# A change to a kernel

A Trainium2 kernel in raw Bass. Each change is traced through the code before it is run; then its result is given, and at the end why.

## The inputs

From the reference program:

~~~python
D_MODEL = 1024
BATCH = 1
SEQ = 256
DEPTH = 2
EPS = 1e-5
HEAD_DIM = 64
SSD_HEADS = 8
SSD_WIDTH = SSD_HEADS * HEAD_DIM
SSD_GROUPS = 2
SSD_STATE = 128
SSD_CHUNK = 128
CONV_K = 4
XBC_WIDTH = SSD_WIDTH + 2 * SSD_GROUPS * SSD_STATE
MOBA_HEADS = 4
MOBA_WIDTH = MOBA_HEADS * HEAD_DIM
MOBA_BLOCK = 256
MOBA_TOPK = 3
MOBA_QBLOCK = 64
SWA_HEADS = 4
SWA_KV_HEADS = 2
SWA_WIDTH = SWA_HEADS * HEAD_DIM
SWA_KV_WIDTH = SWA_KV_HEADS * HEAD_DIM
SWA_WINDOW = 128
SWA_BLOCK = 128
MIX_WIDTH = SSD_WIDTH + MOBA_WIDTH + SWA_WIDTH
N_IN = SSD_WIDTH + XBC_WIDTH + SSD_HEADS + 3 * MOBA_WIDTH + SWA_WIDTH + 2 * SWA_KV_WIDTH
PEER_HEADS = 8
PEER_TOPK = 16
PEER_NKEYS = 128
PEER_EXPERTS = PEER_NKEYS * PEER_NKEYS
PEER_DKEY = 256
PEER_HALF = PEER_DKEY // 2
PEER_CHUNK = 128
NSA_HEADS = 8
NSA_HEAD_DIM = 64
NSA_KV_HEADS = 2
NSA_GROUP = NSA_HEADS // NSA_KV_HEADS
NSA_WIDTH = NSA_HEADS * NSA_HEAD_DIM
KV_WIDTH = NSA_KV_HEADS * NSA_HEAD_DIM
CMP_LEN = 32
CMP_STRIDE = 16
def setup_inputs(seed=0):
    out = dict(first_inputs(seed))
    for name, value in second_inputs(seed + 1).items():
        if name != "x":
            out[name + "_2"] = value
    return out
def setup_inputs(seed=0):
    import zlib
    import numpy as np
    out = dict(_drawn_inputs(seed))
    spreads = {}
    factors = {'norm2_g': 2.884,
     'conv_b': 4.935,
     'ssd_norm_g': 3.953,
     'moba_norm_g': 4.514,
     'swa_sinks': 3.444,
     'swa_norm_g': 4.372,
     'ffn1_pre_g_2': 2.911,
     'ffn1_post_g_2': 3.714,
     'nsa_out_g_2': 3.427,
     'ret_gn_g_2': 6.096,
     'mix_post_g_2': 3.098,
     'xa_pre_g_2': 3.483,
     'xa_post_g_2': 3.343,
     'ffn2_pre_g_2': 5.3,
     'ffn2_post_g_2': 7.359}
    for name, (base, spread) in spreads.items():
        noise = np.random.default_rng([zlib.crc32(name.encode()), seed]).standard_normal(out[name].shape)
        drawn = base * np.exp(spread * noise) if base else spread * noise
        out[name] = __import__('jax').numpy.asarray(drawn.astype(out[name].dtype))
    for name, factor in factors.items():
        out[name] = (out[name] * factor).astype(out[name].dtype)
    return out
~~~

## The kernel

This version passes the check below. Parts that the changes do not touch are left out, as marked.

~~~python
from contextlib import ExitStack
import concourse.bass as bass
import numpy as np
from concourse import mybir
F32 = mybir.dt.float32
F32R = mybir.dt.float32r
U32 = mybir.dt.uint32
ALU = mybir.AluOpType
ACT = mybir.ActivationFunctionType
AX = mybir.AxisListType
P = 128
DEPTH = 2
D = 1024
T = 256
TT = T // P
KC = D // P
# ... lines 17 to 22 left out
LOWEST = -3.0e38
# ... lines 24 to 39 left out
C_ID, C_STRICT, C_KEEP, C_CAUS, C_BAND, C_IOTA, C_END = np.cumsum([0, 128, 128, 384, 256, 384, 128]).tolist()
# ... lines 41 to 44 left out
K2 = dict(zip(["f1", "mix", "xa", "mem", "f2", "pe", "w2", "end"], np.cumsum([0, 8, 8, 8, 8, 8, 32, 256]).tolist()))
# ... lines 46 to 56 left out
    def fill(self, name, n, bank=None, times=1):
# ... lines 58 to 95 left out
    for hf in range(2):
# ... lines 97 to 146 left out
class At:
# ... lines 148 to 151 left out
    def bank(self, name, i=0):
        return self.ps[:, self.plan.fills[name, i][0], :]
# ... lines 154 to 156 left out
    def free(self, name, i=0, it=0):
        b, n = self._use(name, i, it)
        return self.be[b], n + 1
    def filled(self, name, i=0, it=0):
        b, n = self._use(name, i, it)
        return self.bf[b], n + 1
# ... lines 163 to 165 left out
    def fill_sem(self, name, i=0):
        return self.bf[self.plan.fills[name, i][0]]
# ... lines 168 to 180 left out
    def used_sem(self, name, i):
        return self.tu[self.plan.tiles[name, i] % RING]
# ... lines 183 to 186 left out
class Parted:
# ... lines 188 to 196 left out
    def split_free(self, r):
        return self._used[r % 2], 2 * self.turn + (r // 2 + 1)
    def used_sem(self, r):
        return self._used[r % 2]
# ... lines 201 to 208 left out
def two_mixers_and_peer_then_nsa_retention_memory(nc, a, out):
    first = plan_first()
    mid = Plan([DEPTH * c for c in first.count], 0)
# ... lines 212 to 215 left out
    with ctx:
        def sb(name, n, dt=F32):
            return ctx.enter_context(nc.sbuf_tensor(name, [P, n], dt))
        def sem(name):
            return ctx.enter_context(nc.semaphore(name))
# ... lines 221 to 227 left out
        mod = sb("mod", 6 * D)
# ... lines 229 to 232 left out
        hT = ctx.enter_context(nc.sbuf_tensor("hT", [P, KC, T], F32))
        cst = sb("cst", C_END)
        rowp = sb("rowp", R1["end"])
        colp = sb("colp", K2["end"])
# ... lines 237 to 247 left out
        def S(name):
            if name not in signals:
                signals[name] = sem(name)
            return signals[name]
        def at(plan, l):
            return At(plan, l, banks_filled, banks_emptied, tiles_landed, tiles_used, ps, ring)
# ... lines 254 to 257 left out
        def part(plan, l, name, i, after=0):
            n = plan.parts[name, i] + after
            return parted(l * plan.turns + (plan.turn_base + n // 4)), n % 4
        ident = cst[:, C_ID:C_ID + P]
# ... lines 262 to 313 left out
        hT_up = parts_at("hT_upper", [P, KC, T], hT_at)
# ... lines 315 to 321 left out
        hT2 = hT_up, parts_at("hT2_lower", [P, KC, T], work_at + 4 * 12288)
# ... lines 323 to 335 left out
        gr = view(work, 6144, 1024, "p (a n) -> p a n", a=TT)
# ... lines 337 to 358 left out
        SS, RR, RS = st[:, 0:8], st[:, 8:16], st[:, 16:24]
# ... lines 360 to 370 left out
        def _(sp):
# ... lines 372 to 374 left out
            def experts_over(e, slot):
# ... lines 376 to 378 left out
                elif slot < RING:
                    sp.wait_ge(*e.split_free(0))
                    sp.wait_ge(*e.split_free(1))
                sp.sem_inc(S("held"), 1)
# ... lines 383 to 388 left out
            with sp.Fori(0, DEPTH) as l:
# ... lines 390 to 396 left out
                sp.sem_inc(S("held"), 1)
# ... lines 398 to 412 left out
        def _(g):
            for b in range(8):
                g.sem_inc(banks_emptied[b], 1)
            for s in range(RING):
                g.sem_inc(tiles_used[s], 1)
            g.sem_inc(S("first_done"), 1)
            g.sem_inc(S("second_done"), 1)
            for r in range(4):
                g.sem_inc(raw_parted[r], 1)
            for s in range(2):
                g.sem_inc(parts_used[s], 1)
# ... lines 424 to 427 left out
            with g.Fori(0, DEPTH) as l:
# ... lines 429 to 431 left out
                for hf in range(2):
                    with g.Fori(0, GROUPS // 2) as it:
                        for b in range(2):
                            g.wait_ge(S("marked"), l * 64 + it * 2 + (32 * hf + b + 1))
# ... lines 436 to 440 left out
                    with g.Fori(0, TURNS) as it:
                        e = experts(l, hf, it)
                        lower_turn(e)
            with g.Fori(0, DEPTH * second.turns) as it:
                lower_turn(parted(it + second.turn_base))
# ... lines 446 to 459 stand in the diff
                e_, r = part(k.plan, l, name, i)
                pe.wait_ge(*e_.parted(r))
                pe.wait_ge(*k.free(name, i))
# ... lines 463 to 468 left out
                m.then_inc(k.fill_sem(name, i), 1)
                pe.drain().then_inc(e_.used_sem(r), 1)
            def parts_by_token(k, l, name, tile, fill, tiles=2, chunks=KC, cols=NBLK, src=hT2):
                for t in range(TT):
                    pe.wait_ge(*k.free(name, fill + t))
                for i in range(tiles):
# ... lines 475 to 477 left out
                    for t in range(TT):
# ... lines 479 to 484 left out
                        if i == tiles - 1:
                            m.then_inc(k.fill_sem(name, fill + t), 1)
                    if i == tiles - 1:
                        pe.drain().then_inc(e_.used_sem(r), 1)
                    else:
                        m.then_inc(e_.used_sem(r), 1)
            def scores(k, name, i, q, kt):
                pe.wait_ge(*k.free(name, i))
                b = k.bank(name, i)
                mm(b[:, 0:P], q[:, 0:P], kt[:, 0:P], start=True, stop=True, skip_group_check=True)
                mm(b[:, P:3 * P], q[:, P:T], kt, start=True, stop=True, skip_group_check=True)\
                    .then_inc(k.fill_sem(name, i), 1)
            def turn(k, name, i, src):
                pe.wait_ge(*k.free(name, i))
                for j in range(3):
                    m = nc.tensor.transpose(k.bank(name, i)[:, j * P:(j + 1) * P], src[:, j * P:(j + 1) * P], ident)
                m.then_inc(k.fill_sem(name, i), 1)
# ... lines 502 to 507 left out
            with pe.Fori(0, DEPTH) as l:
                k = at(first, l)
                for i in range(12):
                    pe.wait_ge(*k.landed("ada", i))
                    pe.wait_ge(*k.free("ada", i))
# ... lines 513 to 516 left out
                    if i == 0:
                        pe.wait_ge(S("mod_bias"), l * 16 + 16)
                        pe.sem_inc(S("held"), 1)
                    mm(k.bank("ada", i), ones[0:1, :], ada_bias[:, i * NBLK:(i + 1) * NBLK], start=False, stop=False)
                    pe.wait_ge(S("ada_acc"), l * 12 + (i + 1))
# ... lines 522 to 529 stand in the diff
                for i in range(2, 10):
                    parts_by_feature(k, l, "win", i, src=hT1)
# ... lines 532 to 543 left out
                for t in range(TT):
                    pe.wait_ge(*k.free("xs", t))
# ... lines 546 to 548 left out
                    m.then_inc(k.fill_sem("xs", t), 1)
                for g_ in range(2):
                    pe.wait_ge(*k.free("cb", g_))
# ... lines 552 to 554 left out
                    mm(b[:, T:3 * P], conv[:, 4 + g_, P:T], conv[:, 6 + g_, P:T], start=True, stop=True,
                       skip_group_check=True).then_inc(k.fill_sem("cb", g_), 1)
# ... lines 557 to 559 left out
                pe.wait_ge(*k.free("mO"))
# ... lines 561 to 567 left out
                m.then_inc(k.fill_sem("mO"), 1)
# ... lines 569 to 571 left out
                pe.wait_ge(*k.free("sO"))
# ... lines 573 to 578 left out
                m.then_inc(k.fill_sem("sO"), 1)
                def seg(i):
                    name, j = ("seg01", i) if i < 2 else ("seg", i - 2)
                    pe.wait_ge(S("seg_in"), l * SSD_H + (i + 1))
                    pe.wait_ge(*k.free(name, j))
# ... lines 584 to 586 left out
                    mm(b[:, T:3 * P], Aseg[:, i % 2, P:2 * P], tri, start=True, stop=True, skip_group_check=True)\
                        .then_inc(k.fill_sem(name, j), 1)
# ... lines 589 to 595 left out
                pe.wait_ge(*k.free("y", 0))
                pe.wait_ge(*k.free("y", 1))
                for i in range(SSD_H):
                    ssd_y(i)
                    if i + 2 < SSD_H:
# ... lines 601 to 614 stand in the diff
                    parts_by_feature(k, l, "wq", i, src=hT1)
                for i in range(8):
                    pe.wait_ge(*k.emptied("wq", i))
                for i in range(8):
                    t, hp = i // 4, i % 4
                    pe.wait_ge(*k.free("s", i))
                    for j in range(4):
                        c = 4 * hp + j
                        key = colp[:, K1["k1" if j % 2 == 0 else "k2"]:][:, 0:P]
                        m = mm(k.bank("s", i)[:, j * P:(j + 1) * P], qT[:, c, t * P:(t + 1) * P], key,
                               start=True, stop=True, skip_group_check=True)
                    m.then_inc(k.fill_sem("s", i), 1)
                pe.wait_ge(S("chosen"), l + 1)
                for i in range(2):
                    pe.wait_ge(*k.free("eT", i))
# ... lines 630 to 632 left out
                    m.then_inc(k.fill_sem("eT", i), 1)
                for hf in range(2):
                    with pe.Fori(0, GROUPS // 2) as it:
                        for b in range(2):
                            pe.wait_ge(S("hotA"), l * 64 + it * 2 + (32 * hf + b + 1))
                            pe.wait_ge(S("hotB"), l * 64 + it * 2 + (32 * hf + b + 1))
                            for j in range(2):
                                pe.wait_ge(*k.free(f"G{hf}", 2 * b + j, it))
# ... lines 641 to 645 left out
                                m.then_inc(k.fill_sem(f"G{hf}", 2 * b + j), 1)
                    if hf == 0:
                        for i in range(4):
                            pe.wait_ge(*k.free("acc", i))
                            mm(k.bank("acc", i), zeros, cst[:, 0:NBLK], start=True, stop=False,
                               skip_group_check=True)
                    with pe.Fori(0, TURNS) as it:
                        x_ = experts(l, hf, it)
                        for u in range(2):
                            pe.wait_ge(*x_.parted(u))
                            pe.wait_ge(*k.free(f"U{hf}", u, it))
                            for e in range(2):
                                for p_, (w, src) in enumerate(three_passes(hT1)):
                                    w = w[:, u, :].rearrange("p (c n) -> p c n", c=KC)
                                    for c in range(KC):
                                        m = mm(k.bank(f"U{hf}", u)[:, e * T:(e + 1) * T],
                                               w[:, c, e * P:(e + 1) * P], src[:, c, :],
# ... lines 663 to 669 stand in the diff
                            for w, src in three_passes((hid_up, hid_lo)):
                                w = w[:, u, :].rearrange("p (c n) -> p c n", c=2)
                                for c in range(2):
                                    for t in range(TT):
                                        for dh in range(2):
# ... lines 675 to 691 stand in the diff
                        parts_by_feature(k, l, f + "gu", i)
                    for i in range(FC - 8, FC):
                        pe.wait_ge(*k.emptied(f + "gu", i))
# ... lines 695 to 702 stand in the diff
                    parts_by_feature(k, l, "nin", i)
                parts_by_token(k, l, "nin", 10, 10)
# ... lines 705 to 707 left out
                pe.wait_ge(*k.free("hid"))
                for i in range(4):
# ... lines 710 to 718 left out
                    if i == 3:
                        m.then_inc(k.fill_sem("hid"), 1)
                        pe.drain().then_inc(e_.used_sem(r), 1)
                    else:
                        m.then_inc(e_.used_sem(r), 1)
                pe.wait_ge(*k.free("hidT"))
                pe.wait_ge(*k.emptied("hid"))
                pe.sem_inc(S("held"), 1)
# ... lines 727 to 729 left out
                m.then_inc(k.fill_sem("hidT"), 1)
                pe.wait_ge(*k.free("kc"))
# ... lines 732 to 742 left out
                m.then_inc(k.fill_sem("kc"), 1)
                pe.wait_ge(*k.free("cS"))
# ... lines 745 to 755 left out
                m.then_inc(k.fill_sem("cS"), 1)
# ... lines 757 to 762 left out
                def all_values(name, exp_signal, c0):
# ... lines 764 to 766 left out
                    pe.wait_ge(*k.free(name + "O", 0))
                    pe.wait_ge(*k.free(name + "O", 1))
# ... lines 769 to 774 left out
                    pe.drain().then_inc(k.fill_sem(name + "O", 0), 1)
                    pe.drain().then_inc(k.fill_sem(name + "O", 1), 1)
                all_scores("wS", 2)
                pe.wait_ge(S("cprob"), l + 1)
                pe.wait_ge(*k.free("cPT"))
                for j in range(4):
                    m = nc.tensor.transpose(k.bank("cPT")[:, j * P:(j + 1) * P], cPad[:, j * P:(j + 1) * P], ident)
                m.then_inc(k.fill_sem("cPT"), 1)
                pe.wait_ge(*k.emptied("cPT"))
                for t in range(TT):
                    pe.wait_ge(*k.free("cO", t))
# ... lines 786 to 789 left out
                    m.then_inc(k.fill_sem("cO", t), 1)
                all_values("w", "wexp", 2 * HD)
                all_scores("lS", 0)
                for i in range(RH):
                    pe.wait_ge(*k.free("rS", i))
                    b = k.bank("rS", i)
                    mm(b[:, 0:T], kr[:, i, 0:P], qr[:, i, :], start=True, stop=True, skip_group_check=True)
                    mm(b[:, T:3 * P], kr[:, i, P:T], qr[:, i, P:T], start=True, stop=True, skip_group_check=True)\
                        .then_inc(k.fill_sem("rS", i), 1)
                all_values("l", "lexp", 0)
                pe.wait_ge(*k.free("rO", 0))
                pe.wait_ge(*k.free("rO", 1))
                for i in range(RH):
                    pe.wait_ge(*k.emptied("rS", i))
                    c = slice(i * P, (i + 1) * P)
# ... lines 805 to 818 stand in the diff
                for i in (0, 2):
                    parts_by_token(k, l, "xv", i, i, src=memT2)
                for i in range(4):
                    pe.wait_ge(*k.emptied("xT", i))
# ... lines 823 to 827 left out
                for i in range(XH):
                    pe.wait_ge(*k.emptied("xq", i))
                    pe.wait_ge(*k.free("xS", i))
# ... lines 831 to 834 left out
                    m.then_inc(k.fill_sem("xS", i), 1)
                for i in range(XH):
                    pe.wait_ge(S("xprob"), l * XH + (i + 1))
                    pe.wait_ge(*k.free("xPT", i))
# ... lines 839 to 841 left out
                    m.then_inc(k.fill_sem("xPT", i), 1)
                for i in range(XH):
                    pe.wait_ge(*k.emptied("xPT", i))
                    pe.wait_ge(*k.free("xO", i))
# ... lines 846 to 851 left out
                    m.then_inc(k.fill_sem("xO", i), 1)
# ... lines 853 to 858 left out
        def _(act):
            f = nc.scalar.activation
            def root(tag, value):
                act.wait_ge(S(tag + "_inv_var"), value)
                f(RS, RR, ACT.Sqrt).then_inc(S(tag + "_rstd"), 1)
            def take(k, name, i, dst, func=ACT.Copy, src=None, **kw):
                act.wait_ge(*k.filled(name, i))
                f(dst, k.bank(name, i) if src is None else src, func, **kw).then_inc(k.empty_sem(name, i), 1)
            def softmax_exp(buf, heads, neg, total, ready, value, done):
                act.wait_ge(S(ready), value)
                for i in range(heads):
                    for t in range(TT):
                        s = buf[:, i, 0:P] if t == 0 else buf[:, i, P:3 * P]
# ... lines 872 to 880 stand in the diff
                    if plan.parts[name, i] + 2 < len(plan.parts):
                        upper_part(*part(plan, l, name, i, after=2))
            def upper_tokens(k, name, signal):
                for i in range(4):
                    act.wait_ge(*k.filled(name, i))
                    f(hT_up[:, 2 * i:2 * i + 2, :].rearrange("p c t -> p (c t)"), k.bank(name, i), ACT.Copy)\
                        .then_inc(S(signal), 1)
# ... lines 888 to 892 left out
            with act.Fori(0, DEPTH) as l:
# ... lines 894 to 925 left out
                f(stat(72, 16), stat(56, 16), ACT.Exp, scale=-1.0).then_inc(S("sp_exp"), 1)
# ... lines 927 to 952 left out
                for hf in range(2):
                    if hf == 1:
                        act.wait_ge(S("gated"), l * 64 + 32)
                    with act.Fori(0, GROUPS // 2) as it:
                        for b in range(4):
                            act.wait_ge(*k.filled(f"G{hf}", b, it))
                            f(G[:, bass.ds(it * 16 + 4 * b, 4), :],
                              k.bank(f"G{hf}", b).rearrange("p (t a i) -> p t a i", t=4, a=2)[:, :, 0, :],
                              ACT.Copy).then_inc(S("gates_up"), 1)
# ... lines 962 to 968 stand in the diff
                                f(gact[:, u, :, :], k.bank(f"U{hf}", u), ACT.Gelu).then_inc(k.empty_sem(f"U{hf}", u), 1)
            act.wait_ge(S("first_done"), DEPTH + 1)
            act.dma_start(h[:, :, :], a["mem"][0].rearrange("(a p) n -> p a n", a=TT)).then_inc(S("mem_in"), 16)
            act.dma_start(mod[:, 0:D], a["final_g"].rearrange("(o n) -> o n", o=1).broadcast_to([P, D]))\
# ... lines 973 to 976 left out
            act.dma_start(mod[:, R2["end"]:R2["end"] + 484], a["const2"][:, C2["cbias"]:C2["ret"]])\
                .then_inc(S("const2_in"), 16)
            root("mid", 1)
            root("mid", 2)
            k = at(mid, 0)
            for i in (1, 3):
                take(k, "mT", i, memnT[:, 2 * i:2 * i + 2, :])
            with act.Fori(0, DEPTH) as l:
# ... lines 985 to 990 stand in the diff
                act.wait_ge(S("mid_done"), 1)
                act.dma_start(mod[:, 0:R2["end"]], a["row2"][bass.ds(l, 1), :].broadcast_to([P, R2["end"]]))\
                    .then_inc(S("par2_in"), 16)
                act.dma_start(colp[:, 0:K2["end"]], a["col2"][bass.ds(l, 1)].rearrange("o p n -> p (o n)"))\
# ... lines 995 to 1000 stand in the diff
                        if i >= 4:
# ... lines 1002 to 1008 left out
                        take(k, name + "d", i, h[:, i % 2, (i // 2) * NBLK:(i // 2 + 1) * NBLK])
# ... lines 1010 to 1015 stand in the diff
                ahead("nin", 2, 2)
# ... lines 1017 to 1022 left out
                for t in range(TT):
                    take(k, "nin", 12 + t, gr[:, t, :], ACT.Silu)
                ahead("nin", 14, 2)
                for t in range(TT):
                    act.wait_ge(*k.filled("nin", 14 + t))
# ... lines 1028 to 1031 left out
                act.wait_ge(*k.filled("hid"))
# ... lines 1033 to 1039 left out
                for i in range(NSA_H):
                    if i == 0:
                        act.wait_ge(*k.filled("wO", 1))
# ... lines 1043 to 1045 left out
                upper_tokens(k, "oT", "upper2")
                for i in range(4):
                    if i % 2 == 0:
                        ahead("nout", i, 2)
# ... lines 1050 to 1055 stand in the diff
                for i in range(4):
                    if i % 2 == 0:
                        ahead("xv", i, 2)
                    take(k, "xv", i, vx[:, i % 2, (i // 2) * NBLK:(i // 2 + 1) * NBLK])
                for i in range(4):
                    ahead("xq", i)
                    take(k, "xq", i, qx[:, 2 * i:2 * i + 2, :], scale=(2 * P) ** -0.5)
# ... lines 1063 to 1079 left out
        def _(v):
# ... lines 1081 to 1084 left out
            def rstd(tag, value, eps):
# ... lines 1086 to 1089 left out
                v.wait_ge(S(tag + "_rstd"), value)
            def take(k, name, i, dst, src=None, scale=1.0):
                v.wait_ge(*k.filled(name, i))
                v.tensor_scalar(dst, k.bank(name, i) if src is None else src, scale, None, ALU.mult)\
                    .then_inc(k.empty_sem(name, i), 1)
            def masked_max(k, name, i, bias, buf, heads, top):
                v.wait_ge(*k.filled(name, i))
                v.sem_inc(S("held"), 1)
                for t in range(TT):
                    c = slice(0, P) if t == 0 else slice(P, 3 * P)
                    j = top + t * heads + i
                    m = v.tensor_tensor_reduce(out=buf[:, i, c], in0=k.bank(name, i)[:, c], in1=bias[:, c],
                                               scale=1.0, scalar=LOWEST, op0=ALU.add, op1=ALU.max,
# ... lines 1103 to 1111 left out
            def lower_tokens(k, name, lower_, signal, before):
                for i in range(4):
                    v.wait_ge(S(signal), before + (i + 1))
# ... lines 1115 to 1122 left out
            with v.Fori(0, DEPTH) as l:
# ... lines 1124 to 1126 left out
                def normed(g0, value):
                    mean_squares([(x[:, t, :], h[:, t, :]) for t in range(TT)], [D] * TT)
                    rstd("one", value, EPS1)
                    for t in range(TT):
                        v.scalar_tensor_tensor(out=h[:, t, :], in0=x[:, t, :], scalar=RS[:, t:t + 1],
                                               in1=rowp[:, g0:g0 + D], op0=ALU.mult, op1=ALU.mult)
                    v.drain()
                def modulated(shift, signal):
                    for t in range(TT):
                        v.scalar_tensor_tensor(out=h[:, t, :], in0=mod[:, shift + D:shift + 2 * D], scalar=1.0,
# ... lines 1137 to 1144 stand in the diff
                        v.wait_ge(S("x_in"), 16)
                        v.sem_inc(S("held"), 1)
# ... lines 1147 to 1149 left out
                    acc = mod[:, i * NBLK:(i + 1) * NBLK]
# ... lines 1151 to 1197 left out
                v.tensor_scalar(y, u, 1.0, None, ALU.add).then_inc(S("sp_one"), 1)
# ... lines 1199 to 1228 left out
                for t in range(TT):
                    v.wait_ge(*k.filled("xs", t))
# ... lines 1231 to 1237 left out
                for g_ in range(2):
                    v.wait_ge(*k.filled("cb", g_))
                    v.tensor_tensor(cbm[:, g_, :], k.bank("cb", g_)[:, 0:384], keep, ALU.mult)\
                        .then_inc(k.empty_sem("cb", g_), 1)
                def seg_in(i):
                    if i >= 2:
                        v.wait_ge(*k.filled("seg01" if i < 4 else "seg", i - 2 if i < 4 else i - 4))
# ... lines 1245 to 1258 left out
                for name, c0, rc in (("mO", 512, 232), ("sO", 768, 240)):
                    v.wait_ge(*k.filled(name))
# ... lines 1261 to 1273 left out
                for t in range(TT):
                    v.wait_ge(*k.filled("y", t))
# ... lines 1276 to 1285 left out
                for j, (t, c0, n, _) in enumerate(parts[2:]):
                    v.tensor_tensor_reduce(out=tmpA[:, j // 2, (j % 2) * 256:(j % 2 + 1) * 256],
                                           in0=h[:, t, c0:c0 + n], in1=h[:, t, c0:c0 + n], scale=1.0 / n, scalar=0.0,
                                           op0=ALU.mult, op1=ALU.add, accum_out=SS[:, 2 + j:3 + j])
                rstd("one", l * 3 + 2, EPS1)
# ... lines 1291 to 1297 stand in the diff
                        if name == "wout" and i % 2 == 0:
                            ahead("wout", i, 2)
# ... lines 1300 to 1302 left out
                        v.wait_ge(*k.filled(name, i))
                        v.tensor_tensor(tmpA[:, i % 2, :], k.bank(name, i), mod[:, gate0:][:, c], ALU.mult)\
# ... lines 1305 to 1319 left out
                v.sem_inc(S("held"), 1)
# ... lines 1321 to 1373 left out
                for hf in range(2):
                    if hf == 1:
                        for r in range(2):
                            v.wait_ge(*experts(l, 1, 0).split_free(r))
                        v.sem_inc(S("held"), 1)
                    def spread(it, b):
                        v.wait_ge(*k.filled(f"G{hf}", 2 * b + 1, it - 1))
# ... lines 1381 to 1385 left out
                    def collect(it, b):
                        for j in range(2):
                            v.wait_ge(S("gates_up"), l * 128 + it * 4 + (64 * hf + 2 * b + j + 1))
                            both = k.bank(f"G{hf}", 2 * b + j).rearrange("p (t a i) -> p t a i", t=4, a=2)
                            g_ = G[:, bass.ds(it * 16 + (8 * b + 4 * j), 4), :]
                            v.tensor_tensor(g_, g_, both[:, :, 1, :], ALU.add)\
                                .then_inc(k.empty_sem(f"G{hf}", 2 * b + j), 1)
# ... lines 1393 to 1401 left out
                    with v.Fori(0, TURNS) as it:
                        e = experts(l, hf, it)
                        for r in range(4):
                            v.wait_ge(*e.upper(r))
                            lower_part(v, r, slice(0, PART // 2))
                            if r >= 2:
                                u = r - 2
                                v.wait_ge(*k.emptied(f"U{hf}", u, it))
# ... lines 1410 to 1420 left out
            mean_squares([(x[:, t, :], scr[:, 2048 + t * D:2048 + (t + 1) * D]) for t in range(TT)], [D] * TT)
            rstd("mid", 1, EPS1)
            for t in range(TT):
                v.scalar_tensor_tensor(out=x[:, t, :], in0=x[:, t, :], scalar=RS[:, t:t + 1], in1=mod[:, 0:D],
                                       op0=ALU.mult, op1=ALU.mult)
            v.drain()
# ... lines 1427 to 1434 stand in the diff
            for i in (1, 3):
                v.wait_ge(*k.emptied("mT", i))
# ... lines 1437 to 1440 left out
            with v.Fori(0, DEPTH) as l:
                k = at(second, l)
# ... lines 1443 to 1445 left out
                    lower_of(*part(second, l, "f1gu", n))
                def pre_norm(value, n):
# ... lines 1448 to 1463 stand in the diff
                                                       scalar=colp[:, g0 + c:g0 + c + 1],
                                                       in1=hT2[0][:, c, :].bitcast(F32), op0=ALU.mult,
                                                       op1=ALU.subtract)
                        m.then_inc(k.empty_sem(name, i), 1)
                def post_norm(name, value, g0, factor):
                    for i in range(4):
                        v.wait_ge(*k.emptied(name, i))
                    mean_squares([(h[:, t, :], scr[:, 2048 + t * D:2048 + (t + 1) * D]) for t in range(TT)], [D] * TT)
                    rstd("two", value, EPS2)
                    for t in range(TT):
                        v.scalar_tensor_tensor(out=h[:, t, :], in0=h[:, t, :], scalar=RS[:, t:t + 1],
                                               in1=mod[:, g0:g0 + D], op0=ALU.mult, op1=ALU.mult)
                    v.drain()
                    for t in range(TT):
                        v.scalar_tensor_tensor(out=x[:, t, :], in0=h[:, t, :], scalar=factor, in1=x[:, t, :],
                                               op0=ALU.mult, op1=ALU.add)
# ... lines 1480 to 1486 stand in the diff
                        v.wait_ge(*k.filled(name + "gu", i + 1))
                        gate_, up_ = sgate[:, i // 2 % 2, :], k.bank(name + "gu", i + 1)
# ... lines 1489 to 1495 left out
                    post_norm(name + "d", l * 10 + (r + 1), R2[name], 0.5)
# ... lines 1497 to 1503 stand in the diff
                    ahead("nin", i)
                    v.wait_ge(*k.filled("nin", i))
# ... lines 1506 to 1529 left out
                v.wait_ge(*k.filled("hidT"))
# ... lines 1531 to 1537 left out
                v.wait_ge(*k.filled("kc"))
# ... lines 1539 to 1547 left out
                v.wait_ge(*k.filled("cS"))
                v.tensor_tensor(cS, k.bank("cS")[:, 0:240], cb3, ALU.add).then_inc(k.empty_sem("cS"), 1)
# ... lines 1550 to 1564 left out
                def maxima(name, top, signal):
# ... lines 1566 to 1568 left out
                    v.tensor_scalar(stat(top + 16, 16), stat(top, 16), -1.0, None, ALU.mult).then_inc(S(signal), 1)
# ... lines 1570 to 1575 left out
                def combine(name, br):
                    for t in range(TT):
                        v.wait_ge(*k.filled(name, t))
# ... lines 1579 to 1590 left out
                v.wait_ge(*k.filled("cO", 1))
# ... lines 1592 to 1597 left out
                v.wait_ge(*k.filled("wPT", NSA_H - 1))
                combine("wO", 2)
                maxima("lS", 72, "lmax")
                for i in range(RH):
                    v.wait_ge(*k.filled("rS", i))
# ... lines 1603 to 1615 left out
                for t in range(TT):
                    v.wait_ge(*k.filled("rO", t))
                    v.tensor_copy(h[:, t, 512:D], k.bank("rO", t)).then_inc(k.empty_sem("rO", t), 1)
# ... lines 1619 to 1637 left out
                for t in range(TT):
                    v.tensor_tensor(ro[t], ro[t], column(RS[:, 4 * t:4 * t + 4], P), ALU.mult)
                v.drain()
                for t in range(TT):
                    v.tensor_tensor(h[:, t, 512:D], h[:, t, 512:D], mod[:, R2["ret"]:R2["ret"] + 512], ALU.mult)
# ... lines 1643 to 1650 stand in the diff
                pre_norm(l * 10 + 7, 2)
                for c in range(KC):
                    v.tensor_scalar(memT2[0][:, c, :], memnT[:, c, :], colp[:, K2["mem"] + c:K2["mem"] + c + 1], None,
                                    ALU.mult)
                v.drain()
                for c in range(KC):
                    m = v.scalar_tensor_tensor(out=memT2[1][:, c, :], in0=memnT[:, c, :],
# ... lines 1658 to 1664 stand in the diff
                    v.wait_ge(*k.filled("xS", i))
                    v.tensor_reduce(stat(264 + 2 * i, 2), k.bank("xS", i).rearrange("p (t n) -> p t n", t=TT), AX.X,
# ... lines 1667 to 1735 left out
def kernel(**inputs):
# ... lines 1737 to 1741 left out
    for l in range(DEPTH):
# ... lines 1743 to 1761 left out
        q, kc, vc, ks, vs, kw, vw, ga, qr, kr, vr, gr = np.split(w, np.cumsum([512] + [128] * 6 + [24] + [512] * 3), 1)
# ... lines 1763 to 1789 left out
~~~

## The check

Each version is built for the chip and then run in the instruction-level simulator with its race detector on. The run must end, and the outputs must be finite and agree with the reference within bounds. A version can fail by a data race, a semaphore race, a deadlock, NaN or inf, wrong values, a read of memory that it has not written, or a refusal by the build. The simulator fills memory that was never written with NaN and refuses most reads of bytes that still belong to an earlier tile. The race detector takes semaphore waits and drains, with what follows from them, as order. Queue order serves between TensorE's matmuls and transposes, except in the row-tile case below; on another engine it does not order a compute instruction's write after an earlier compute instruction's read, whatever the distance. It also counts as data races, when nothing orders them, two engines on one PSUM bank and 32-partition quadrant, reads included; two matmuls from different row tiles of one tiling mode into one bank and quadrant; and two Pool instructions in which different Q7 cores both read or both write the same 16 partitions, the cores being counted from each operand's start partition. A wait on an engine's compute instruction covers its earlier compute instructions. Most reads of SBUF or PSUM bytes last written under another tensor's name are refused, padding included.

## Change 1, to the kernel above

~~~diff
--- before.py
+++ after.py
@@ -446,14 +446,19 @@
         @block.tensor
         def _(pe):
             mm = nc.tensor.matmul
-            def transposes(k, name, src):
-                for i in range(4):
-                    pe.wait_ge(*k.free(name, i))
-                    for j in range(4):
-                        c, t = 2 * i + j // 2, j % 2
-                        m = nc.tensor.transpose(k.bank(name, i)[:, j * P:(j + 1) * P],
-                                                src[:, t, c * P:(c + 1) * P], ident)
-                    m.then_inc(k.fill_sem(name, i), 1)
+            def transposes(k, name, src, signal, value):
+                for t in range(TT):
+                    pe.wait_ge(S(signal), value + (t + 1))
+                    pe.sem_inc(S("held"), 1)
+                    for i in range(4):
+                        if t == 0:
+                            pe.wait_ge(*k.free(name, i))
+                        for e in range(2):
+                            c = 2 * i + e
+                            m = nc.tensor.transpose(k.bank(name, i)[:, (2 * e + t) * P:(2 * e + t + 1) * P],
+                                                    src[:, t, c * P:(c + 1) * P], ident)
+                        if t == TT - 1:
+                            m.then_inc(k.fill_sem(name, i), 1)
             def three_passes(src):
                 return (lower, src[0]), (upper, src[1]), (upper, src[0])
             def parts_by_feature(k, l, name, i, src=hT2):
@@ -522,8 +527,7 @@
                     mm(k.bank("ada", i), ones, mod[:, i * NBLK:(i + 1) * NBLK], start=False, stop=True)\
                         .then_inc(k.fill_sem("ada", i), 1)
                     pe.drain().then_inc(k.used_sem("ada", i), 1)
-                pe.wait_ge(S("h1"), l + 1)
-                transposes(k, "hT", h)
+                transposes(k, "hT", h, "h1", l * TT)
                 for i in range(4):
                     pe.wait_ge(*k.emptied("hT", i))
                 parts_by_token(k, l, "win", 0, 0, src=hT1)
@@ -601,14 +605,12 @@
                         seg(i + 2)
                 pe.drain().then_inc(k.fill_sem("y", 0), 1)
                 pe.drain().then_inc(k.fill_sem("y", 1), 1)
-                pe.wait_ge(S("ycat"), l + 1)
-                transposes(k, "yT", h)
+                transposes(k, "yT", h, "ycat", l * TT)
                 for i in range(4):
                     pe.wait_ge(*k.emptied("yT", i))
                 parts_by_token(k, l, "wout", 0, 0, src=hT1)
                 parts_by_token(k, l, "wout", 2, 2, src=hT1)
-                pe.wait_ge(S("h2"), l + 1)
-                transposes(k, "h2T", h)
+                transposes(k, "h2T", h, "h2", l * TT)
                 for i in range(4):
                     pe.wait_ge(*k.emptied("h2T", i))
                 for i in range(8):
@@ -663,7 +665,6 @@
                                                start=(p_ == 0 and c == 0), stop=(p_ == 2 and c == KC - 1),
                                                skip_group_check=True)
                             m.then_inc(k.fill_sem(f"U{hf}", u), 1)
-                            pe.drain().then_inc(x_.used_sem(u), 1)
                         for u in range(2):
                             pe.wait_ge(*x_.parted(2 + u))
                             pe.wait_ge(S("gated"), l * 64 + it * 2 + (32 * hf + u + 1))
@@ -675,17 +676,15 @@
                                             m = mm(k.bank("acc", 2 * t + dh), src[:, u, c, t * P:(t + 1) * P],
                                                    w[:, c, dh * NBLK:(dh + 1) * NBLK], start=False, stop=False,
                                                    skip_group_check=True)
-                            m.then_inc(x_.used_sem(2 + u), 1)
+                            m.then_inc(x_.used_sem(2 + u), 2)
                 for i in range(4):
                     mm(k.bank("acc", i)[:, 0:2], zeros, cst[:, 0:2], start=False, stop=True,
                        skip_group_check=True).then_inc(k.fill_sem("acc", i), 1)
-            pe.wait_ge(S("memn"), 1)
-            transposes(at(mid, 0), "mT", h)
+            transposes(at(mid, 0), "mT", h, "memn", 0)
             with pe.Fori(0, DEPTH) as l:
                 k = at(second, l)
                 def ffn(f, n):
-                    pe.wait_ge(S("pre2"), l * 4 + (n + 1))
-                    transposes(k, f + "T", h)
+                    transposes(k, f + "T", h, "pre2", (l * 4 + n) * TT)
                     for i in range(4):
                         pe.wait_ge(*k.emptied(f + "T", i))
                     for i in range(FC):
@@ -695,8 +694,7 @@
                     for nb in range(2):
                         parts_by_token(k, l, f + "d", 6 * nb, 2 * nb, tiles=6, chunks=FC, src=hid2)
                 ffn("f1", 0)
-                pe.wait_ge(S("pre2"), l * 4 + 2)
-                transposes(k, "nT", h)
+                transposes(k, "nT", h, "pre2", (l * 4 + 1) * TT)
                 for i in range(4):
                     pe.wait_ge(*k.emptied("nT", i))
                 for i in range(10):
@@ -805,14 +803,12 @@
                     three_blocks(k.bank("rO", 0)[:, c], k.bank("rO", 1)[:, c], rS[:, i, :], vr[:, 0, c], vr[:, 1, c])
                 pe.drain().then_inc(k.fill_sem("rO", 0), 1)
                 pe.drain().then_inc(k.fill_sem("rO", 1), 1)
-                pe.wait_ge(S("ocat"), l + 1)
-                transposes(k, "oT", h)
+                transposes(k, "oT", h, "ocat", l * TT)
                 for i in range(4):
                     pe.wait_ge(*k.emptied("oT", i))
                 parts_by_token(k, l, "nout", 0, 0)
                 parts_by_token(k, l, "nout", 2, 2)
-                pe.wait_ge(S("pre2"), l * 4 + 3)
-                transposes(k, "xT", h)
+                transposes(k, "xT", h, "pre2", (l * 4 + 2) * TT)
                 pe.wait_ge(S("memT"), l + 1)
                 for i in range(4):
                     parts_by_feature(k, l, "xk", i, src=memT2)
@@ -872,9 +868,9 @@
                         j = t * heads + i
                         m = f(s, s, ACT.Exp, bias=st[:, neg + j:neg + j + 1], accum_out=st[:, total + j:total + j + 1])
                 m.then_inc(S(done), 1)
-            def upper_part(e, r):
+            def upper_part(e, r, used=None):
                 act.wait_ge(*e.landed(r))
-                act.wait_ge(*e.split_free(r))
+                act.wait_ge(*(used or e.split_free(r)))
                 f(upper[:, r % 2, :], raw[:, r, :], ACT.Copy).then_inc(upper_ready, 1)
             def parts_ahead(plan, l, name, first_, n):
                 for i in range(first_, first_ + n):
@@ -962,7 +958,7 @@
                     with act.Fori(0, TURNS) as it:
                         e = experts(l, hf, it)
                         for r in range(4):
-                            upper_part(e, r)
+                            upper_part(e, r, k.filled(f"U{hf}", r - 2, it) if r >= 2 else None)
                             if r >= 2:
                                 u = r - 2
                                 act.wait_ge(*k.filled(f"U{hf}", u, it))
@@ -985,6 +981,16 @@
                 k = at(second, l)
                 for n in range(2):
                     upper_part(*part(second, l, "f1gu", n))
+                act.wait_ge(S("par2_in"), l * 32 + 32)
+                act.sem_inc(S("held"), 1)
+                def upper_gains(name, g0):
+                    for i in range(4):
+                        act.wait_ge(*k.filled(name, i))
+                        act.sem_inc(S("held"), 1)
+                        for c in (2 * i, 2 * i + 1):
+                            m = f(hT_up[:, c, :], k.bank(name, i)[:, (c % 2) * T:(c % 2 + 1) * T], ACT.Copy,
+                                  scale=colp[:, g0 + c:g0 + c + 1])
+                        m.then_inc(S("upper_gain"), 1)
                 def ahead(name, first_, n=1):
                     parts_ahead(second, l, name, first_, n)
                 act.wait_ge(S("second_done"), l + 1)
@@ -995,6 +1001,7 @@
                     .then_inc(S("par2_in"), 16)
                 def ffn(name, r):
                     root("two", l * 10 + r)
+                    upper_gains(name + "T", K2[name])
                     for i in range(0, FC, 2):
                         ahead(name + "gu", i)
                         act.wait_ge(*k.filled(name + "gu", i))
@@ -1010,6 +1017,7 @@
                     root("two", l * 10 + (r + 1))
                 ffn("f1", 1)
                 root("two", l * 10 + 3)
+                upper_gains("nT", K2["mix"])
                 for i in range(2):
                     ahead("nin", i)
                     take(k, "nin", i, qn[:, 2 * i:2 * i + 2, :], scale=HD ** -0.5)
@@ -1050,6 +1058,7 @@
                     take(k, "nout", i, h[:, i % 2, (i // 2) * NBLK:(i // 2 + 1) * NBLK])
                 root("two", l * 10 + 6)
                 root("two", l * 10 + 7)
+                upper_gains("xT", K2["xa"])
                 for i in range(4):
                     ahead("xk", i)
                     take(k, "xk", i, kx[:, 2 * i:2 * i + 2, :])
@@ -1137,8 +1146,8 @@
                                                in1=h[:, t, :], op0=ALU.add, op1=ALU.mult)
                     v.drain()
                     for t in range(TT):
-                        m = v.tensor_tensor(h[:, t, :], h[:, t, :], mod[:, shift:shift + D], ALU.add)
-                    m.then_inc(S(signal), 1)
+                        v.tensor_tensor(h[:, t, :], h[:, t, :], mod[:, shift:shift + D], ALU.add)\
+                            .then_inc(S(signal), 1)
                 for i in range(12):
                     if i == RING:
                         v.wait_ge(S("par1_in"), l * 32 + 32)
@@ -1291,7 +1300,7 @@
                 for j, (t, c0, n, g0) in enumerate(parts):
                     m = v.scalar_tensor_tensor(out=h[:, t, c0:c0 + n], in0=h[:, t, c0:c0 + n], scalar=RS[:, j:j + 1],
                                                in1=rowp[:, g0:g0 + n], op0=ALU.mult, op1=ALU.mult)
-                m.then_inc(S("ycat"), 1)
+                m.then_inc(S("ycat"), TT)
                 lower_tokens(k, "yT", hT1[1], "upper1", l * 12 + 4)
                 def add_gated(name, gate0, bank_of):
                     for i in range(4):
@@ -1427,8 +1436,7 @@
             mean_squares([(h[:, t, :], scr[:, 2048 + t * D:2048 + (t + 1) * D]) for t in range(TT)], [D] * TT)
             rstd("mid", 2, EPS2)
             for t in range(TT):
-                m = v.tensor_scalar(h[:, t, :], h[:, t, :], RS[:, t:t + 1], None, ALU.mult)
-            m.then_inc(S("memn"), 1)
+                v.tensor_scalar(h[:, t, :], h[:, t, :], RS[:, t:t + 1], None, ALU.mult).then_inc(S("memn"), 1)
             k = at(mid, 0)
             for i in (0, 2):
                 take(k, "mT", i, memnT[:, 2 * i:2 * i + 2, :])
@@ -1448,16 +1456,12 @@
                     mean_squares([(x[:, t, :], h[:, t, :]) for t in range(TT)], [D] * TT)
                     rstd("two", value, EPS2)
                     for t in range(TT):
-                        m = v.tensor_scalar(h[:, t, :], x[:, t, :], RS[:, t:t + 1], None, ALU.mult)
-                    m.then_inc(S("pre2"), 1)
-                def gains(name, g0):
+                        v.tensor_scalar(h[:, t, :], x[:, t, :], RS[:, t:t + 1], None, ALU.mult)\
+                            .then_inc(S("pre2"), 1)
+                def gains(name, g0, value):
                     for i in range(4):
-                        v.wait_ge(*k.filled(name, i))
+                        v.wait_ge(S("upper_gain"), value + (i + 1))
                         v.sem_inc(S("held"), 1)
-                        for c in (2 * i, 2 * i + 1):
-                            v.tensor_scalar(hT2[0][:, c, :], k.bank(name, i)[:, (c % 2) * T:(c % 2 + 1) * T],
-                                            colp[:, g0 + c:g0 + c + 1], None, ALU.mult)
-                        v.drain()
                         for c in (2 * i, 2 * i + 1):
                             m = v.scalar_tensor_tensor(out=hT2[1][:, c, :],
                                                        in0=k.bank(name, i)[:, (c % 2) * T:(c % 2 + 1) * T],
@@ -1480,7 +1484,7 @@
                     v.drain()
                 def ffn(name, n, r):
                     pre_norm(l * 10 + r, n)
-                    gains(name + "T", K2[name])
+                    gains(name + "T", K2[name], (l * 4 + n) * 4)
                     for i in range(0, FC, 2):
                         ahead(name + "gu", i, 2)
                         v.wait_ge(*k.emptied(name + "gu", i))
@@ -1497,7 +1501,7 @@
                 v.wait_ge(S("par2_in"), l * 32 + 32)
                 ffn("f1", 0, 1)
                 pre_norm(l * 10 + 3, 1)
-                gains("nT", K2["mix"])
+                gains("nT", K2["mix"], l * 16 + 4)
                 ahead("nin", 0, 2)
                 for s in range(2):
                     i = 2 + s
@@ -1643,8 +1647,7 @@
                 v.drain()
                 for t in range(TT):
                     v.wait_ge(*k.emptied("nin", 12 + t))
-                    m = v.tensor_tensor(h[:, t, 512:D], h[:, t, 512:D], gr[:, t, :], ALU.mult)
-                m.then_inc(S("ocat"), 1)
+                    v.tensor_tensor(h[:, t, 512:D], h[:, t, 512:D], gr[:, t, :], ALU.mult).then_inc(S("ocat"), 1)
                 lower_tokens(k, "oT", hT2[1], "upper2", l * 8)
                 ahead("nout", 0, 4)
                 post_norm("nout", l * 10 + 6, R2["mix"], 1.0)
@@ -1658,7 +1661,7 @@
                                                scalar=colp[:, K2["mem"] + c:K2["mem"] + c + 1],
                                                in1=memT2[0][:, c, :].bitcast(F32), op0=ALU.mult, op1=ALU.subtract)
                 m.then_inc(S("memT"), 1)
-                gains("xT", K2["xa"])
+                gains("xT", K2["xa"], l * 16 + 8)
                 for name in ("xk", "xv", "xq"):
                     ahead(name, 0, 4)
                 for i in range(XH):
~~~

### Trace

1. The hunks, in order.
- `transposes`: token tile outermost, a wait on `S(signal)` at `value + (t + 1)` per tile, bank columns `(2 * e + t) * P`, fill on `t == TT - 1`.
- Callers hT, yT, h2T, mT, `f + "T"`, nT, oT, xT: the outer wait moves inside, with values scaled by TT.
- Expert loop, PE: the drain on `x_.used_sem(u)` is removed, and `used_sem(2 + u)` goes up by 2.
- `upper_part`: optional `used`; in the expert loop r = 2, 3 wait on `k.filled(f"U{hf}", r - 2, it)`.
- ScalarE, second loop: new `act.wait_ge(S("par2_in"), l * 32 + 32)`, a `held` increment, and `upper_gains` (writes `hT_up`, reads the T banks and `colp`, increments `upper_gain`) with calls in `ffn`, for nT and for xT.
- VectorE: h1, h2, memn, pre2 and ocat are incremented per tile, ycat by TT. `gains` waits on `upper_gain` and loses its first pass and its drain.

2. Bank layout. Old: j = 0..3, c = 2i + j//2, t = j%2, column j·128. New: column (2e + t)·128 with c = 2i + e, so j = 2e + t. The layout is identical: (e=1, t=0) lands at 256 and (e=1, t=1) at 384. All four `k.free` waits are taken at t = 0 before each bank's first write. The fill sits on the bank's last transpose, and the Trainium skill, PSUM — Partial Sum Buffer, states that matmuls complete in program order, so it covers the t = 0 writes.

3. Signal counts.
- h1, h2: `modulated` gives 2 per layer. PE waits 1, 2 at l = 0 and 3, 4 at l = 1.
- memn: 1, 2 against waits 1, 2.
- pre2: four `pre_norm` per layer give 8. f1 at l = 0 waits 1, 2; nT 3, 4; xT 5, 6; f2 with n = 3 waits 7, 8; l = 1 starts at 9, 10 and ends at 16.
- ocat: 1, 2, then 3, 4.
- ycat: one increment of 2, waits at 1 and 2. The wait at 1 is passed by a jump from 0 to 2, and that single increment is the only one able to meet it in the layer.
Is h[:, 0, :] complete at the first count? Its last writer is the instruction carrying the increment or, for ycat, an earlier VectorE instruction, and a wait on the carrying instruction covers earlier VectorE writes. PE reading tile 0 while VectorE writes h[:, 1, :] touches disjoint bytes.

4. Expert slot counts. `used_sem(r)` is `_used[r % 2]`, and `split_free(r)` wants `2 * turn + (r // 2 + 1)`, with 1 seeded by `g.sem_inc(parts_used[s], 1)`. Before, a turn added 1 + 1 per semaphore; now it adds 0 + 2. Turn n, r = 0 wants 2n + 1: the value after turn n − 1 is 1 + 2n, met. r = 2 wants 2n + 2, which now appears only after the matmuls on part 2, so any waiter on `split_free(2)` inside an expert turn would stall. ScalarE's wait is replaced by the U fill, which follows the last matmul reading part u. Whether `lower_part` or `lower_turn` waits on `split_free` stands in left-out lines; the printed VectorE line waits only on `e.upper(r)`. The printed outside waits use r = 0, 1 and remain satisfiable. This hunk gives no finding from printed lines.

5. `upper_gain` counts. ScalarE adds 4 per call, in order f1T, nT, xT, f2T. VectorE waits from `(l * 4 + n) * 4`: f1 1..4, nT `l * 16 + 4` 5..8, xT 9..12, f2 13..16; l = 1 begins at 17. These agree. The bank is read by ScalarE first and by VectorE after the wait, so the two engines never share it at once. The removed `v.wait_ge(*k.filled(name, i))` is carried through ScalarE's own `filled` wait, and the removed drain by the semaphore on the `hT_up` write. For xT, ScalarE needs pre2 5, 6, which `pre_norm(l * 10 + 7, 2)` posts before `gains`, so no cycle forms there. `scale=colp[:, g0 + c:g0 + c + 1]` is a [128, 1] SBUF pointer with `ACT.Copy`; the Trainium skill, ScalarE: Activation LUTs, lists per-partition pointer scales as ACTIVATE operands. `hT_up` is `hT2[0]`, the same name VectorE wrote.

6. The new `par2_in` wait: who increments it, and when? ScalarE's program in the second loop now reads:
- `upper_part(*part(second, l, "f1gu", n))` twice
- `act.wait_ge(S("par2_in"), l * 32 + 32)` (new)
- `act.wait_ge(S("second_done"), l + 1)`, `act.wait_ge(S("mid_done"), 1)`
- `act.dma_start(mod[:, 0:R2["end"]], a["row2"]...).then_inc(S("par2_in"), 16)`
- `act.dma_start(colp[:, 0:K2["end"]], a["col2"]...)` with `.then_inc(S("par2_in"), 16)`.
The wait is not inside `def upper_gains`; it stands at loop level above the definition and is emitted once per trip, ahead of the two DMAs.

7. Counting. VectorE's unchanged wait is `v.wait_ge(S("par2_in"), l * 32 + 32)`: 32 at l = 0, 64 at l = 1. The two printed DMAs give 16 + 16 per trip, exactly those values. A further producer would let VectorE's wait pass before the parameters landed, which its count of 32 per layer excludes. The pre-loop DMAs printed post `mem_in` and `const2_in`; lines 973 to 976 are left out. So on entry to l = 0 `par2_in` is 0, and ScalarE wants 32.

8. Can anything raise it? Both DMAs are issued by ScalarE itself, later in its stream. The Trainium skill, DMA: Bandwidth & Descriptors, states that semaphore waits happen on the issuing sequencer before dispatch, and that DMA engines only consume what was queued. ScalarE stops at the wait and the DMAs are never issued. VectorE then stops at its own `par2_in` wait before `ffn("f1", 0, 1)`, pre2 stays 0, and PE stops in `transposes(k, "f1T", ...)` wanting 1. This holds on every schedule.

9. Remaining places. The added `held` increments only raise a counter that several engines already increment, and no printed line waits on it. The write of `hT_up` by ScalarE after earlier PE reads is chained through `filled` of the T bank, which follows those matmuls in PE order; it lies after the stall in any case. No SBUF or PSUM is added, one semaphore is.

10. Weighing. Steps 2 and 3 close for the first half of the kernel. Step 4 leaves a possible earlier stall on unseen lines, which would be a hang as well. The certain fault is in steps 6 to 8: ScalarE waits for `par2_in` ≥ 32 at l = 0 of the second loop before issuing the two DMAs that supply it. The run should hang there.

Verdict before the run: it deadlocks (chance of passing: 2 in 100).

### Result

The version deadlocked.

~~~text
DeadlockException: Deadlock detected!
simulate(): machine quiescent with 10 timeline(s) still parked — deadlock:
  Core 0: ACT waits for an instruction of its own.
  The program has branches, so an instruction said to be still to come may never run.
  Core 0: ACT is stuck at I-9478 (EventSemaphore, just after kernel.py:874): par2_in (Sem190) is 0 and must be >= 32. ACT I-9487 (DMACopy, kernel.py:998) would add 16, but comes 4 instructions after this wait, on the same engine; 1 more instruction would add to it.
  Core 0: SP is stuck at I-13580 (FusedRegOps, just before kernel.py:387): raw2_parted (Sem130) is 153 and must be >= 155. PL I-1484 (TensorTensor, kernel.py:368) would add 1, but PL is stuck at it; 27 more instructions would add to it.
  Core 0: PE is stuck at I-3628 (EventSemaphore, just before kernel.py:458): pre2 (Sem158) is 0 and must be >= 1. DVE I-12144 (TensorScalarPtr, kernel.py:1459) would add 1, but comes 9 instructions after I-12133, where DVE is stuck; 7 more instructions would add to it.
  Core 0: PL is stuck at I-1484 (TensorTensor, kernel.py:368): upper_ready (Sem134) is 306 and must be >= 307. A
~~~

## Trying a fix

Steps 6 to 8 found it: par2_in is 0 and must be >= 32 at ACT I-9478, while I-9487 comes four instructions later on ACT. The wait must follow both DMAs, yet precede the first colp read in upper_gains; just above ffn does both.

~~~diff
--- before.py
+++ after.py
@@ -982,6 +982,4 @@
                 for n in range(2):
                     upper_part(*part(second, l, "f1gu", n))
-                act.wait_ge(S("par2_in"), l * 32 + 32)
-                act.sem_inc(S("held"), 1)
                 def upper_gains(name, g0):
                     for i in range(4):
@@ -1000,4 +998,6 @@
                 act.dma_start(colp[:, 0:K2["end"]], a["col2"][bass.ds(l, 1)].rearrange("o p n -> p (o n)"))\
                     .then_inc(S("par2_in"), 16)
+                act.wait_ge(S("par2_in"), l * 32 + 32)
+                act.sem_inc(S("held"), 1)
                 def ffn(name, r):
                     root("two", l * 10 + r)
~~~

Both DMAs are now issued before ScalarE waits, so par2_in reaches 32, then 64, and every later colp read is ordered after them. The next trip's DMAs follow second_done, likely posted after VectorE has consumed all upper_gain counts. The expert loops already ran without a reported fault. What stays untested is the second loop: the upper_gain handover, the tile-wise pre2 and ocat waits, and any left-out line that touches hT_up. Chance of passing: 85 in 100.

The patched version passed the check.

The patch puts both DMAs ahead of ScalarE's wait, and the run shows that the second loop now completes; the patched version was not run on a chip. This cures the fault and keeps every part of the change. The `second_done` remark is marked as likely and stays unproven in detail.

## Why change 1 failed

The rule comes from the code and the message: an engine cannot pass a wait that only its own later instructions satisfy. Before the change, ScalarE issued these DMAs without a printed wait on `par2_in`, and `gains` read `colp` on VectorE, whose own wait is met by DMAs that another engine issues.

A chip would hang too (not run): the instructions that raise `par2_in` stand behind the wait in ScalarE's own stream, so no timing lets it pass.

The trace in hindsight. Steps 6 to 8 decided it. One remark in step 4 is false: the printed waits outside the expert loop do not use r = 0, 1 alone, since `upper_part` called from `parts_ahead` waits on `split_free(r)` with r = `n % 4`. Those turns keep one `used_sem` increment per part, so the step's conclusion stands. Step 4 also left open a stall on left-out lines (`lower_part`, `lower_turn`); the first run reached the second loop and the patched version keeps that hunk, so no stall on `split_free` occurs in the simulator. Step 7 inferred past left-out lines that `par2_in` is 0 on entry; the message prints 0. Step 9's remark on `held` covered printed lines alone, and the patched version still has that increment.

To carry over. When a change adds a semaphore wait to an engine that also issues the DMAs or instructions incrementing that semaphore, check, from the first loop trip on, that the awaited count can be reached without any increment that stands behind the wait in that engine's own stream.
